# A change to a kernel

A Trainium2 kernel in raw Bass. Each change is traced through the code before it is run; then its result is given, and at the end why.

## The inputs

From the reference program:

~~~python
D_MODEL = 1024
BATCH = 1
SEQ = 256
DEPTH = 2
CONV_CH = D_MODEL // 2
CONV_WIDTH = 31
NSA_HEADS = 8
NSA_KV_HEADS = 2
HEAD_DIM = (D_MODEL // 2) // NSA_HEADS
CMP_BLOCK = 32
CMP_STRIDE = 16
CMP_HIDDEN = 256
SEL_BLOCK = 64
SEL_TOP_N = 16
WINDOW = 512
Q_BLOCK = 128
FORCE_SCORE = 1e4
SHORT_CONV_WIDTH = 3
MEM_LEN = 256
XA_HEADS = 4
XA_HEAD_DIM = D_MODEL // XA_HEADS
N_GROUPS = 4
EXPERTS_PER_GROUP = 8
N_EXPERTS = N_GROUPS * EXPERTS_PER_GROUP
EXPERT_HIDDEN = D_MODEL // 2
EXPERT_TOP_K = 2
DISPATCH_ROWS = 256
DN_ALPHA = (2 * DEPTH) ** 0.25
DN_BETA = (8 * DEPTH) ** -0.25
LN_EPS = 1e-5
NEG_INF = -1e30
KV_COLS = NSA_KV_HEADS * HEAD_DIM
EVEN_SPLIT_SIZES = (CONV_CH, CONV_CH, NSA_HEADS * HEAD_DIM, KV_COLS, KV_COLS, KV_COLS, KV_COLS, KV_COLS, KV_COLS, 3 * NSA_HEADS)
EVEN_IN_COLS = sum(EVEN_SPLIT_SIZES)
kernel_name = 'hybrid_conformer_nsa_shortconv_hmoe'
~~~

The reference program's inputs, by name, type and shape:

~~~text
x: float32 [1, 256, 1024]
mem: float32 [1, 256, 1024]
mem_wk: float32 [1024, 1024]
mem_wv: float32 [1024, 1024]
ev_w_in: float32 [1, 1024, 2328]
ev_conv_w: float32 [1, 31, 512]
ev_conv_b: float32 [1, 512]
ev_cnorm_g: float32 [1, 512]
ev_cnorm_b: float32 [1, 512]
ev_cmp_pe_k: float32 [1, 32, 64]
ev_cmp_w1_k: float32 [1, 2048, 256]
ev_cmp_w2_k: float32 [1, 256, 64]
ev_cmp_pe_v: float32 [1, 32, 64]
ev_cmp_w1_v: float32 [1, 2048, 256]
ev_cmp_w2_v: float32 [1, 256, 64]
ev_w_out: float32 [1, 1024, 1024]
od_w_in: float32 [1, 1024, 3072]
od_conv_w: float32 [1, 3, 1024]
od_w_out: float32 [1, 1024, 1024]
ln_mix_g: float32 [2, 1024]
ln_mix_b: float32 [2, 1024]
xa_wq: float32 [2, 1024, 1024]
xa_wo: float32 [2, 1024, 1024]
ln_xa_g: float32 [2, 1024]
ln_xa_b: float32 [2, 1024]
moe_wg: float32 [2, 1024, 4]
moe_bg: float32 [2, 4]
moe_we: float32 [2, 1024, 4, 8]
moe_be: float32 [2, 4, 8]
moe_w1: float32 [2, 32, 1024, 512]
moe_w3: float32 [2, 32, 1024, 512]
moe_w2: float32 [2, 32, 512, 1024]
ln_ffn_g: float32 [2, 1024]
ln_ffn_b: float32 [2, 1024]
~~~

## The kernel

This version passes the check below. Parts that the changes do not touch are left out, as marked.

~~~python
from contextlib import ExitStack
import concourse.bass as bass
from concourse import mybir
F32 = mybir.dt.float32
BF16 = mybir.dt.bfloat16
U32 = mybir.dt.uint32
I32 = mybir.dt.int32
ACT = mybir.ActivationFunctionType
ALU = mybir.AluOpType
AX = mybir.AxisListType.X
P = 128
D = 1024
S = 256
TT = S // P
KC = D // P
DEPTH = 2
# ... lines 17 to 21 left out
HD = (D // 2) // HEADS
CMP_STRIDE = 16
NCMP = (S - 32) // CMP_STRIDE + 1
XH = 4
# ... lines 26 to 35 stand in the diff
GELU_A = 0.044715
GELU_B = 0.7978845608028654
LN_COUNT = 3 * DEPTH
C_CB, C_CG, C_CN, C_OD, C_PK, C_PV, C_ALL = 0, 4, 8, 12, 36, 52, 68
class Steps:
    def __init__(self, eng, sem):
        self.eng, self.sem, self.n = eng, sem, 0
    def mark(self, ins):
        ins.then_inc(self.sem, 1)
        self.n += 1
        return self.n
    def wait(self, n=None):
        self.eng.wait_ge(self.sem, self.n if n is None else n)
    def do(self, ins):
        self.mark(ins)
        self.wait()
def program(nc, T, out):
    ctx = ExitStack()
    with ctx:
        def sb(name, shape, dt=F32):
            return ctx.enter_context(nc.sbuf_tensor(name, shape, dt))
        def sem(name):
            return ctx.enter_context(nc.semaphore(name))
        ring = sb("ring", [P, RING, 4096])
# ... lines 60 to 64 left out
        mem_kT = sb("mem_kT", [P, KC, S])
        mem_v = sb("mem_v", [P, TT, D])
        gb = sb("gb", [P, 2, D])
# ... lines 68 to 74 stand in the diff
        probT = sb("probT", [P, 2, 2, TT, S])
        z = prob[:, 0:1, :, :].rearrange("p o a (b s) -> p (o a) b s", b=2)
        ghid, gtmp = probT[0:64, 0, 0, 0, :], probT[0:64, 0, 0, 1, :]
# ... lines 78 to 86 left out
        ident = sb("ident", [P, P])
# ... lines 88 to 95 left out
        zero16 = sb("zero16", [P, 512], BF16)
        half = sb("half", [P, TT])
        iota = sb("iota", [P, CAP])
        eps = sb("eps", [P, 1])
        round_caps = sb("round_caps", [P, ROUNDS - 1])
# ... lines 101 to 112 left out
        ohg = sb("ohg", [P, TT, NG])
        esel = sb("esel", [P, TT, 8])
        etmp = sb("etmp", [P, TT, NG, EPG])
# ... lines 116 to 126 stand in the diff
            for names, sizes in shapes:
                n = 1
                for x_ in sizes:
                    n *= x_
                v_ = flat[:, at:at + n]
                at += n
                if len(sizes) > 1:
# ... lines 134 to 148 stand in the diff
        mv = sb("mv", [P, TT, 2])
        rstd = sb("rstd", [P, TT, 1])
        esum = sb("esum", [P, TT, NG])
        vare = sb("vare", [P, TT, 1])
        banks = [ctx.enter_context(nc.psum_tensor(f"bank{i}", [P, 512], F32)) for i in range(8)]
        loaded = [sem(f"loaded{i}") for i in range(RING)]
# ... lines 155 to 197 left out
        rounds_ready = sem("rounds_ready")
        held_over = sem("held_over")
        shift_done = [sem(f"shift_done{L}") for L in range(DEPTH)]
        class Family:
            def __init__(self, name):
                self.w1_used = sem(f"{name}_w1_used")
                self.hid_done = sem(f"{name}_hid_done")
# ... lines 205 to 211 stand in the diff
                self.y_done = sem(f"{name}_y_done")
                self.y_ready = sem(f"{name}_y_ready")
                self.scattered = sem(f"{name}_scattered")
                self.disp_built = sem(f"{name}_disp_built")
                self.disp_gated = sem(f"{name}_disp_gated")
                self.gather_done = sem(f"{name}_gather_done")
                self.gathered = sem(f"{name}_gathered")
        main = Family("first")
        over = [Family(f"more{L}") for L in range(DEPTH)]
        slot_of, slot_uses, slot_last = {}, [0] * RING, [None] * RING
        order = []
        bank_of, fills, rotation = {}, [0] * 8, [0]
        moe_base = []
        def slot(key):
            return ring[:, slot_of[key][0], :]
        def wait_loaded(eng, key):
            s, n = slot_of[key]
            eng.wait_ge(loaded[s], 16 * n)
        def claim(pe, key, bank=None):
            b = rotation[0] if bank is None else bank
            if bank is None:
                rotation[0] = (b + 1) % 8
            if fills[b]:
                pe.wait_ge(bank_drained[b], fills[b])
            fills[b] += 1
            bank_of[key] = (b, fills[b])
            return banks[b]
        def filled(ins, key):
            ins.then_inc(bank_filled[bank_of[key][0]], 1)
        def wait_filled(eng, key):
            b, n = bank_of[key]
            eng.wait_ge(bank_filled[b], n)
            return banks[b]
        def drained(ins, key):
            ins.then_inc(bank_drained[bank_of[key][0]], 1)
# ... lines 247 to 256 stand in the diff
        def _(sp):
            at = [0]
            def load(key, dst_view, src):
                s = at[0] % RING
                at[0] += 1
                last = slot_last[s]
                if last is not None:
                    sp.wait_ge(last[0], last[1])
# ... lines 265 to 268 left out
                sp.dma_start(dst_view(ring[:, s, :]), src).then_inc(loaded[s], 16)
# ... lines 270 to 275 left out
            sp.dma_start(x[:, :, :], T["x"][0].rearrange("(t p) d -> p t d", p=P)).then_inc(x_loaded, 16)
            load_cols("av", T["ev_w_in"][0], 0)
            load_cols("ag", T["ev_w_in"][0], 512)
            sp.dma_start(rows1[0:TAPS * CC, :], T["ev_conv_w"][0].rearrange("j (c p) -> (j c) p", p=P)).then_inc(rows_loaded, 16)
            for c, n in ((C_CB, "ev_conv_b"), (C_CG, "ev_cnorm_g"), (C_CN, "ev_cnorm_b")):
                sp.dma_start(rows2[c:c + CC, :], T[n][0].rearrange("(c p) -> c p", p=P)).then_inc(rows_loaded, 16)
            sp.dma_start(rows2[C_OD:C_OD + 24, :], T["od_conv_w"][0].rearrange("j (c p) -> (j c) p", p=P)).then_inc(rows_loaded, 16)
            for c, n in ((C_PK, "ev_cmp_pe_k"), (C_PV, "ev_cmp_pe_v")):
                sp.dma_start(rows2[c:c + 16, :], T[n][0].rearrange("(j l) d -> j (l d)", l=2)).then_inc(rows_loaded, 16)
            sp.dma_start(gb[:, :, :], T["mem"][0].rearrange("(t p) d -> p t d", p=P)).then_inc(mem_loaded, 16)
# ... lines 286 to 289 left out
            load_cols("mk1", T["mem_wk"], 512)
            for b, n in enumerate(("ev_cmp_w1_k", "ev_cmp_w1_v")):
                load(f"c{b}", lambda r: r.rearrange("p (j n) -> p j n", j=16),
                     T[n][0].rearrange("(j p) n -> p j n", p=P))
            load_cols("mv0", T["mem_wv"], 0)
# ... lines 295 to 301 stand in the diff
                    load_out("wo_mix0a", T["ev_w_out"][0], 0)
                    load_out("wo_mix0b", T["ev_w_out"][0], 512)
                else:
                    for h in range(2):
                        for part, c0 in (("c", D), ("h", 2 * D), ("b", 0)):
# ... lines 307 to 309 left out
                for h in range(2):
                    load_cols(f"xq{L}{h}", T["xa_wq"][L], 512 * h)
                for h in range(2):
                    load_out(f"xo{L}{'ab'[h]}", T["xa_wo"][L], 512 * h)
# ... lines 314 to 338 stand in the diff
                sp.dma_start(out[0, t * P:(t + 1) * P, :], x[:, t, :]).then_inc(stored, 16)
            sp.wait_ge(stored, 16 * TT)
        @block.tensor
        def _(pe):
            mm = nc.tensor.matmul
# ... lines 344 to 351 left out
            def transposed(key, src):
                for t in range(TT):
                    for h in range(2):
                        ps = claim(pe, (key, t, h))
                        if key[0] == "n" and h == 0:
                            if t == 1 or key[1] % 3 == 2:
                                keep_warm(ps, (20, 10)[t])
                            pe.wait_ge(n_ready, 2 * key[1] + t + 1)
# ... lines 360 to 577 left out
            for L in range(DEPTH):
# ... lines 579 to 652 left out
                for t in range(TT):
                    for h in range(2):
                        wait_drained(pe, (("n", 3 * L + 1), t, h))
                    for k in range(KC):
                        ins = mm(ps[:, t * 64:t * 64 + NG + NE], xT[:, k, t * P:(t + 1) * P], wr[:, L, k, :],
                                 start=(k == 0), stop=(k == KC - 1))
                filled(ins, ("lg", L))
                acc = []
                for t in range(TT):
                    for h in range(2):
                        acc.append(claim(pe, ("f", 3 * L + 2, t, h), bank=2 * t + h))
                for a in acc:
                    mm(a[:, :], zero16[:, 0:P], zero16[:, :], start=True, stop=False, skip_group_check=True)
                rotation[0] = 4
                ps = claim(pe, ("pos", L))
                keep_warm(ps, 15)
                pe.wait_ge(mask_ready, L + 1)
                mm(ps[:, 0:NE], tri[:, :], mask[:, 0, :], start=True, stop=True)
                mm(ps[:, NE:2 * NE], tri[:, :], mask[:, 1, :], start=True, stop=False)
                mm(ps[:, NE:2 * NE], ones[:, :], mask[:, 0, :], start=False, stop=True)
                mm(ps[:, 64:64 + NE], ones[:, :], mask[:, 0, :], start=True, stop=False)
                filled(mm(ps[:, 64:64 + NE], ones[:, :], mask[:, 1, :], start=False, stop=True), ("pos", L))
                pe.wait_ge(bank_drained[7], fills[7])
                keep_warm(banks[7], 6)
# ... lines 677 to 783 stand in the diff
                    transposed(("n", 3 * L + 2), x)
        def gain_bias(eng, ops, st, i, t):
            eng.wait_ge(gb_loaded, 32 * (i + 1))
            if i < LN_COUNT - 1:
                for h in range(2):
                    wait_filled(eng, (("n", i), t, h))
            else:
                eng.wait_ge(n_ready, 2 * i + t + 1)
            st.do(ops.tensor_tensor(x[:, t, :], x[:, t, :], gb[:, 0, :], ALU.mult))
            ops.tensor_tensor(x[:, t, :], x[:, t, :], gb[:, 1, :], ALU.add).then_inc(x_ready[t], 1)
        def norm_dve(st, v, i):
            if i == 0:
                v.wait_ge(small_loaded, 16 * 12)
            def stats(t):
                if i:
                    v.wait_ge(x_ready[t], i)
                for h in range(2):
                    key = ("f", i, t, h)
                    ps = wait_filled(v, key)
                    xx = x[:, t, h * 512:(h + 1) * 512]
                    drained(nc.vector.scalar_tensor_tensor(out=xx, in0=xx, scalar=ALPHA, in1=ps[:, :], op0=ALU.mult, op1=ALU.add), key)
                    wait_drained(v, key)
                    st.mark(nc.vector.bn_stats(out=bn[:, t, h, :], in_=xx))
                st.wait()
                nc.vector.bn_aggr(out=mv[:, t, :], in_=bn[:, t, :, :].rearrange("p a b -> p (a b)")).then_inc(ln_stats, 1)
            def plain(t):
                v.wait_ge(ln_rstd, 2 * i + t + 1)
                nc.vector.tensor_scalar(x[:, t, :], x[:, t, :], mv[:, t, 0:1], rstd[:, t, :], ALU.subtract, ALU.mult).then_inc(n_ready, 1)
            def to_xT(t):
# ... lines 813 to 818 left out
                drained(nc.vector.tensor_tensor(o, o, lngT[:, i, 1, 4:8].unsqueeze(2).to_broadcast([P, 4, P]), ALU.add), (("n", i), t, 1))
# ... lines 820 to 832 left out
        def norm_act(a, i):
            for t in range(TT):
                ps = wait_filled(a, (("n", i), t, 0))
                for k in range(4):
                    ins = nc.scalar.activation(xT[:, k, t * P:(t + 1) * P], ps[:, k * P:(k + 1) * P], ACT.Identity,
                                               scale=lngT[:, i, 0, k:k + 1], bias=lngT[:, i, 1, k:k + 1])
                drained(ins, (("n", i), t, 0))
        @block.vector
        def _(v):
            st = Steps(v, dve_step)
            tt, ts, stt, cp = nc.vector.tensor_tensor, nc.vector.tensor_scalar, nc.vector.scalar_tensor_tensor, nc.vector.tensor_copy
            nc.vector.memset(zero16[:, :], 0.0).then_inc(zero_ready, 1)
# ... lines 845 to 852 stand in the diff
                for h in range(2):
                    if h:
                        ps = wait_filled(v, (("x",), t, h))
                        drained(cp(xT[:, 4 * h:4 * h + 4, t * P:(t + 1) * P], ps[:, :].rearrange("p (k s) -> p k s", k=4)), (("x",), t, h))
            ps = wait_filled(v, ("cols",))
            ts(cw[:, 0:TAPS * CC], ps[:, 0:TAPS * CC], 0.5, None, ALU.mult)
            drained(cp(cols[:, :], ps[:, P:P + C_ALL]), ("cols",))
            wait_drained(v, ("cols",))
            for c in range(CC):
                v.wait_ge(sig_ready, c + 1)
                ps = banks[bank_of[("a", c)][0]]
                drained(stt(out=aT[:, c, PAD:PAD + S], in0=scr[:, c % 2, :], scalar=1.0, in1=ps[:, 0:S], op0=ALU.add, op1=ALU.mult), ("a", c))
            for t in range(TT):
                ps = wait_filled(v, (("mem",), t, 1))
                drained(cp(memT[:, 4:8, t * P:(t + 1) * P], ps[:, :].rearrange("p (k s) -> p k s", k=4)), (("mem",), t, 1))
# ... lines 868 to 877 left out
            for k in range(TAPS):
                for c in range(CC):
                    w = cw[:, k * CC + c:k * CC + c + 1]
                    src = aT[:, c, k:k + S]
# ... lines 882 to 989 left out
            for L in range(DEPTH):
# ... lines 991 to 1054 left out
                tt(rs[:, 2, :], top[:, :, 1, 1], top[:, :, 1, 0], ALU.subtract).then_inc(eexp_in, 1)
# ... lines 1056 to 1062 left out
                for t in range(TT):
                    ins = tt(mk[:, t, :, :], ohg[:, t, :].unsqueeze(2).to_broadcast([P, NG, EPG]),
                             esel[:, t, :].unsqueeze(1).to_broadcast([P, NG, EPG]), ALU.mult)
# ... lines 1066 to 1093 stand in the diff
                st.do(tt(rs[:, 4, :], rs[:, 4, :], rs[:, 1, :], ALU.mult))
                st.do(nc.vector.reciprocal(rs[:, 4, :], rs[:, 4, :]))
                st.do(tt(rs[:, 5, :], rs[:, 4, :], rs[:, 3, :], ALU.mult))
# ... lines 1097 to 1099 left out
                v.wait_ge(mask_ready, L + 1)
                st.do(tt(esel[:, :, :], e01[:, 0, :, :], e01[:, 1, :, :], ALU.add))
                for t in range(TT):
# ... lines 1103 to 1165 stand in the diff
            st = Steps(a, act_step)
            act, cp = nc.scalar.activation, nc.scalar.copy
            for t in range(TT):
                ps = wait_filled(a, (("x",), t, 0))
                drained(cp(xT[:, 0:4, t * P:(t + 1) * P], ps[:, :].rearrange("p (k s) -> p k s", k=4)), (("x",), t, 0))
            for c in range(CC):
# ... lines 1172 to 1174 left out
                act(scr[:, c % 2, :], ps[:, S:2 * S], ACT.Tanh, scale=0.5).then_inc(sig_ready, 1)
            for t in range(TT):
                ps = wait_filled(a, (("mem",), t, 0))
                drained(cp(memT[:, 0:4, t * P:(t + 1) * P], ps[:, :].rearrange("p (k s) -> p k s", k=4)), (("mem",), t, 0))
            a.wait_ge(consts_ready, 2)
            cp(causal16[:, :], causal[:, :])
            cp(ident16[:, :], ident[:, :]).then_inc(masks16_ready, 1)
            for j in range(2):
                ps = wait_filled(a, ("q", j))
                drained(nc.scalar.mul(qT[:, 2 * j:2 * j + 2, :], ps[:, :].rearrange("p (c s) -> p c s", c=2), HD ** -0.5), ("q", j))
# ... lines 1185 to 1252 left out
            for L in range(DEPTH):
# ... lines 1254 to 1265 left out
                def xexps(h):
# ... lines 1267 to 1272 left out
                    drained(act(prob[:, h % 2, 1, 0:S], ps[:, S:2 * S], ACT.Exp, bias=stat[:, o + 1:o + 2], accum_out=stat[:, o + 3:o + 4]), ("xs", L, h))
                def evac_xo(h):
                    ps = wait_filled(a, ("xo", L, h))
                    drained(cp(oT[:, 2 * h:2 * h + 2, :], ps[:, :].rearrange("p (c s) -> p c s", c=2)), ("xo", L, h))
# ... lines 1277 to 1285 left out
                for t in range(TT):
                    ins = act(esum[:, t, :], g8[:, t, 0:NG], ACT.Exp, bias=rs[:, 0, t:t + 1], accum_out=rs[:, 1, t:t + 1])
                    if t == 0:
                        st.mark(ins)
                ins.then_inc(gexp, 1)
# ... lines 1291 to 1321 stand in the diff
        def _(g):
            st = Steps(g, pool_step)
            ms, sel = nc.gpsimd.memset, nc.gpsimd.affine_select
            st.do(ms(ident[:, :], 0.0))
# ... lines 1326 to 1328 left out
            def small(dst, src):
                g.dma_start(dst, src).then_inc(small_loaded, 16)
# ... lines 1331 to 1335 left out
            for m in range(2):
                for s, n in enumerate(("ln_mix", "ln_xa", "ln_ffn")):
                    dst = lngT[:, :, m, :].rearrange("p (l s) k -> p s l k", s=3)[:, s, :, :]
                    g.dma_start(dst, T[f"{n}_{'gb'[m]}"].rearrange("l (p k) -> p l k", k=KC)).then_inc(small_loaded, 16)
            g.dma_start(rbias[:, :, 0:NG], T["moe_bg"].unsqueeze(0).to_broadcast([P, DEPTH, NG])).then_inc(bias_loaded, 16)
            g.dma_start(rbias[:, :, NG:NG + NE], T["moe_be"].rearrange("l g e -> l (g e)").unsqueeze(0).to_broadcast([P, DEPTH, NE])).then_inc(bias_loaded, 16)
# ... lines 1342 to 1393 left out
~~~

## The check

Each version is built for the chip and then run in the instruction-level simulator with its race detector on. The run must end, and the outputs must be finite and agree with the reference within bounds. A version can fail by a data race, a semaphore race, a deadlock, NaN or inf, wrong values, a read of memory that it has not written, or a refusal by the build. The simulator fills memory that was never written with NaN and refuses most reads of bytes that still belong to an earlier tile.

## Change 1, to the kernel above

~~~diff
--- before.py
+++ after.py
@@ -26,10 +26,12 @@
 NG = 4
 EPG = 8
 NE = NG * EPG
-CAP = 64
-PAIRS = NE // 2
+CAP = 32
+Q = 4
 ROUNDS = S // CAP
 RING = 6
+SETS = RING // 3
+TURNS = NE // SETS
 ALPHA = (2 * DEPTH) ** 0.25
 EPS = 1e-5
 NEG = -1e30
@@ -68,7 +70,7 @@
         qT = sb("qT", [P, CC, S])
         aT = sb("aT", [P, CC, PAD + S])
         kT = sb("kT", [P, 2, 2 * S])
-        xgT = kT[:, :, :].rearrange("p a b -> p (a b)").rearrange("p (k s) -> p k s", k=KC)
+        xgT = kT[:, :, :].rearrange("p a b -> p (a b)")[:, 0:KC * CAP].rearrange("p (k s) -> p k s", k=KC)
         blocks = sb("blocks", [P, 2, 16, 2, 16])
         v_sb = sb("v_sb", [P, TT, 2, P])
         prob = sb("prob", [P, 2, 2, 2 * S])
@@ -116,11 +118,11 @@
         e01 = sb("e01", [P, 2, TT, EPG])
         rs = sb("rs", [P, 8, TT])
         mask = sb("mask", [P, TT, NE])
-        place = sb("place", [P, TT, NE + 2])
-        gate = sb("gate", [P, TT, NE + 2])
-        counts = sb("counts", [P, 4, PAIRS])
-        rounds = sb("rounds", [P, PAIRS, 2], I32)
-        shifted = sb("shifted", [P, TT, 2])
+        place = sb("place", [P, TT, NE])
+        gate = sb("gate", [P, TT, NE])
+        counts = sb("counts", [P, 4, NE])
+        rounds = sb("rounds", [P, NE, 2], I32)
+        shifted = sb("shifted", [P, TT, 1])
         def carve(t, shapes):
             flat = t[:].rearrange({3: "p a b -> p (a b)", 4: "p a b c -> p (a b c)", 5: "p a b c d -> p (a b c d)"}[len(t.shape)])
             at, found = 0, []
@@ -134,15 +136,15 @@
                     v_ = v_.rearrange(f"p ({names}) -> p {names}", **dict(zip(names.split(), sizes)))
                 found.append(v_)
             return found
-        hid, hidT, th, u512 = carve(probT, [("n", (512,)), ("c s", (4, P)), ("n", (512,)), ("n", (512,))])
+        hid, hidT, th, glu = carve(probT, [("n", (P,)), ("c s", (4, CAP)), ("n", (P,)), ("n", (P,))])
         y, comb, disp, dispg = carve(prob, [
-            ("n", (D,)),
+            ("n", (D // Q,)),
             ("n", (S,)),
-            ("t e s", (TT, 2, CAP)),
-            ("t e s", (TT, 2, CAP))])
-        more_disp, more_dispg = carve(blocks, [("t e s", (TT, 2, CAP)), ("t e s", (TT, 2, CAP))])
-        (more_xgT,) = carve(qT, [("k s", (KC, P))])
-        (more_y,) = carve(aT, [("n", (D,))])
+            ("t s", (TT, CAP)),
+            ("t q s", (TT, Q, CAP))])
+        more_disp, more_dispg = carve(blocks, [("t s", (TT, CAP)), ("t q s", (TT, Q, CAP))])
+        (more_xgT,) = carve(qT, [("k s", (KC, CAP))])
+        (more_y,) = carve(aT, [("n", (D // Q,))])
         more_comb = scr[:, 0, :]
         u = sb("u", [P, S])
         bn = sb("bn", [P, TT, 2, 6])
@@ -205,7 +207,6 @@
                 self.tanh_done = sem(f"{name}_tanh_done")
                 self.glu_done = sem(f"{name}_glu_done")
                 self.hidden_ready = sem(f"{name}_hidden_ready")
-                self.hidT_done = sem(f"{name}_hidT_done")
                 self.hidT_ready = sem(f"{name}_hidT_ready")
                 self.comb_done = sem(f"{name}_comb_done")
                 self.comb_ready = sem(f"{name}_comb_ready")
@@ -247,10 +248,10 @@
         def wait_drained(eng, key):
             b, n = bank_of[key]
             eng.wait_ge(bank_drained[b], n)
-        def load_rounds(eng, pair):
-            at_ = rounds[0:1, bass.ds(pair, 1), :] if not isinstance(pair, int) else rounds[0:1, pair:pair + 1, :]
+        def load_rounds(eng, e):
+            at_ = rounds[0:1, bass.ds(e, 1), :] if not isinstance(e, int) else rounds[0:1, e:e + 1, :]
             n = eng.value_load(at_[:, 0, 0:1], min_val=0, max_val=ROUNDS - 1)
-            before = eng.value_load(at_[:, 0, 1:2], min_val=0, max_val=8)
+            before = eng.value_load(at_[:, 0, 1:2], min_val=0, max_val=TT * S // CAP)
             return n, before
         block = ctx.enter_context(nc.Block())
         @block.sync
@@ -295,7 +296,7 @@
             load_cols("mv1", T["mem_wv"], 512)
             PARTS = (("moe_w1", "w1_used"), ("moe_w3", "hid_done"), ("moe_w2", "y_done"))
             def expert_weights(name, L, i, j):
-                w = T[name][L].rearrange("(i j) a b -> i j a b", j=2)[i, j]
+                w = T[name][L].rearrange("(i j) a b -> i j a b", j=SETS)[i, j]
                 return w.rearrange("(p k) n -> p (k n)", p=P)
             for L in range(DEPTH):
                 if L == 0:
@@ -314,25 +315,27 @@
                 for s in range(RING):
                     if slot_last[s] is not None:
                         sp.wait_ge(slot_last[s][0], slot_last[s][1])
-                    sp.dma_start(ring[:, s, :], expert_weights(PARTS[s // 2][0], L, 0, s % 2)).then_inc(loaded[s], 16)
+                    sp.dma_start(ring[:, s, :], expert_weights(PARTS[s % 3][0], L, 0, s // 3)).then_inc(loaded[s], 16)
                 moe_base.append(list(slot_uses))
                 sp.wait_ge(rounds_ready, L + 1)
-                with sp.Fori(1, PAIRS) as i:
-                    n, before = load_rounds(sp, i - 1)
-                    for s in range(RING):
-                        if s % 2 == 0:
+                e0 = L * NE
+                with sp.Fori(1, TURNS) as i:
+                    for j in range(SETS):
+                        n, before = load_rounds(sp, i * SETS + (j - SETS))
+                        for m in range(3):
                             with sp.If(n > 0):
-                                sp.wait_ge((over[L].w1_used, over[L].hid_done, over[L].y_done)[s // 2], before + n)
+                                sp.wait_ge((over[L].w1_used, over[L].hid_done, over[L].y_done)[m], before + n)
                                 sp.sem_inc(held_over, 1)
-                            sp.wait_ge((main.w1_used, main.hid_done, main.y_done)[s // 2], i + L * PAIRS)
-                        sp.dma_start(ring[:, s, :], expert_weights(PARTS[s // 2][0], L, i, s % 2)).then_inc(loaded[s], 16)
-                n, before = load_rounds(sp, PAIRS - 1)
-                with sp.If(n > 0):
-                    sp.wait_ge(over[L].scattered, before + n)
-                    sp.sem_inc(held_over, 1)
+                            sp.wait_ge((main.w1_used, main.hid_done, main.y_done)[m], i * SETS + (e0 + j - SETS + 1))
+                            sp.dma_start(ring[:, 3 * j + m, :], expert_weights(PARTS[m][0], L, i, j)).then_inc(loaded[3 * j + m], 16)
+                for j in range(SETS):
+                    n, before = load_rounds(sp, NE - SETS + j)
+                    with sp.If(n > 0):
+                        sp.wait_ge(over[L].scattered, before + n)
+                        sp.sem_inc(held_over, 1)
                 for s in range(RING):
-                    slot_uses[s] += PAIRS
-                    slot_last[s] = ((main.w1_used, main.hid_done, main.y_done)[s // 2], (L + 1) * PAIRS)
+                    slot_uses[s] += TURNS
+                    slot_last[s] = ((main.w1_used, main.hid_done, main.y_done)[s % 3], e0 + NE - SETS + s // 3 + 1)
                 at[0] = 0
             for t in reversed(range(TT)):
                 sp.wait_ge(x_ready[t], LN_COUNT)
@@ -677,107 +680,94 @@
                 for b in range(4, 7):
                     pe.wait_ge(bank_drained[b], fills[b])
                 rotation[0] = 4
-                b1, b3 = banks[4:6]
-                bY = banks[6:8]
+                bX, b1, b3, bY = banks[4:8]
+                qs = [slice(q * CAP, (q + 1) * CAP) for q in range(Q)]
                 def gather(fam, d):
+                    for t in range(TT):
+                        for q in range(Q):
+                            w = D // Q
+                            ins = mm(bX[qs[q], 0:w], d[:, t, :], x[:, t, q * w:(q + 1) * w], start=(t == 0), stop=(t == TT - 1))
+                    ins.then_inc(fam.gather_done, 1)
+                def hidden(fam, m, slot_, xg):
+                    w = ring[:, slot_, :].rearrange("p (k n) -> p k n", k=KC)
                     for k in range(KC):
-                        for t in range(TT):
-                            src = x[:, t, :].rearrange("p (q k) -> p k q", k=KC)[:, k, :]
-                            ins = mm(bY[k // 4][:, (k % 4) * P:(k % 4 + 1) * P], src, d[:, t, :, :].rearrange("p e s -> p (e s)"),
-                                     start=(t == 0), stop=(t == TT - 1))
-                        if k % 4 == 3:
-                            ins.then_inc(fam.gather_done, 1)
-                def hidden(fam, m, xg):
-                    for k in range(KC):
-                        for j in range(2):
-                            w = ring[:, 2 * m + j, :].rearrange("p (k n) -> p k n", k=KC)
-                            ins = mm((b1, b3)[m][j * CAP:(j + 1) * CAP, :], xg[:, k, j * CAP:(j + 1) * CAP], w[:, k, :],
+                        for q in range(Q):
+                            ins = mm((b1, b3)[m][qs[q], 0:P], xg[:, k, :], w[:, k, q * P:(q + 1) * P],
                                      start=(k == 0), stop=(k == KC - 1))
                     ins.then_inc((fam.w1_used, fam.hid_done)[m], 1)
                 def turn(fam, dg):
+                    for t in range(TT):
+                        ins = nc.tensor.transpose(bX[:, S + t * P:S + (t + 1) * P], dg[:, t, :, :].rearrange("p q s -> p (q s)"), ident[:, :])
+                    ins.then_inc(fam.comb_done, 1)
+                def results(fam, slot_):
+                    w = ring[:, slot_, :].rearrange("p (c n) -> p c n", c=4)
+                    n = D // Q
                     for c in range(4):
-                        ins = nc.tensor.transpose(b1[:, c * P:(c + 1) * P], hid[:, :].rearrange("p (q c) -> p c q", c=4)[:, c, :], ident[:, :])
-                    ins.then_inc(fam.hidT_done, 1)
-                    for t in range(TT):
-                        ins = nc.tensor.transpose(b3[:, t * P:(t + 1) * P], dg[:, t, :, :].rearrange("p e s -> p (e s)"), ident[:, :])
-                    ins.then_inc(fam.comb_done, 1)
-                def results(fam):
-                    for c in range(4):
-                        for h in range(2):
-                            for j in range(2):
-                                w = ring[:, 4 + j, :].rearrange("p (c n) -> p c n", c=4)
-                                ins = mm(bY[h][j * CAP:(j + 1) * CAP, :], hidT[:, c, j * CAP:(j + 1) * CAP],
-                                         w[:, c, h * 512:(h + 1) * 512], start=(c == 0), stop=(c == 3))
+                        for q in range(Q):
+                            ins = mm(bY[qs[q], 0:n], hidT[:, c, :], w[:, c, q * n:(q + 1) * n], start=(c == 0), stop=(c == 3))
                     ins.then_inc(fam.y_done, 1)
                 def scatter(fam, cb, yy):
-                    for t in range(TT):
-                        for h in range(2):
-                            ins = mm(acc[2 * t + h][:, :], cb[:, t * P:(t + 1) * P], yy[:, h * 512:(h + 1) * 512],
-                                     start=False, stop=False, skip_group_check=True)
+                    for q, t in ((0, 0), (2, 0), (1, 1), (3, 1), (1, 0), (3, 0), (0, 1), (2, 1)):
+                        n = D // Q
+                        ins = mm(acc[2 * t + q // 2][:, (q % 2) * n:(q % 2 + 1) * n], cb[qs[q], t * P:(t + 1) * P], yy[qs[q], :],
+                                 start=False, stop=False, skip_group_check=True)
                     ins.then_inc(fam.scattered, 1)
-                p0 = L * PAIRS
-                g0 = L * (PAIRS + 1)
+                e0 = L * NE
                 for t in range(TT):
                     pe.wait_ge(x_ready[t], 3 * L + 2)
-                pe.wait_ge(main.disp_built, p0 + 1)
+                pe.wait_ge(main.disp_built, e0 + 1)
                 gather(main, disp)
-                def pair(i, last):
-                    n1 = i + (L * PAIRS + 1)
-                    pe.wait_ge(main.gathered, i * 2 + 2 * (p0 + 1))
-                    for m in range(2):
-                        for j in range(2):
-                            s = 2 * m + j
-                            pe.wait_ge(loaded[s], (i + (moe_base[L][s] + 1)) * 16)
-                        if m == 1:
-                            pe.wait_ge(main.comb_ready, i + (g0 + 1))
-                        hidden(main, m, xgT)
-                    pe.wait_ge(main.y_ready, i + (g0 + 1))
+                def expert(i, j, last):
+                    e = i * SETS + j
+                    n1 = i * SETS + (e0 + j + 1)
+                    ready = [(i + (moe_base[L][3 * j + m] + 1)) * 16 for m in range(3)]
+                    pe.wait_ge(main.gathered, n1)
+                    pe.wait_ge(loaded[3 * j], ready[0])
+                    hidden(main, 0, 3 * j, xgT)
+                    pe.wait_ge(loaded[3 * j + 1], ready[1])
+                    hidden(main, 1, 3 * j + 1, xgT)
+                    pe.wait_ge(main.disp_gated, n1)
+                    turn(main, dispg)
                     if not last:
-                        pe.wait_ge(main.disp_built, i + (p0 + 2))
+                        pe.wait_ge(main.disp_built, n1 + 1)
                         gather(main, disp)
-                    pe.wait_ge(main.hidden_ready, n1)
-                    pe.wait_ge(main.disp_gated, i + (p0 + 1))
-                    turn(main, dispg)
+                    pe.wait_ge(loaded[3 * j + 2], ready[2])
+                    pe.wait_ge(main.hidT_ready, n1)
+                    results(main, 3 * j + 2)
+                    pe.wait_ge(main.comb_ready, n1)
+                    pe.wait_ge(main.y_ready, n1)
                     scatter(main, comb, y)
-                    for s in (4, 5):
-                        pe.wait_ge(loaded[s], (i + (moe_base[L][s] + 1)) * 16)
-                    pe.wait_ge(main.hidT_ready, n1)
-                    if not last:
-                        pe.wait_ge(main.gathered, i * 2 + 2 * (p0 + 2))
-                    results(main)
                     pe.wait_ge(rounds_ready, L + 1)
-                    n, before = load_rounds(pe, i)
-                    with pe.Fori(0, ROUNDS - 1) as q:
-                        with pe.If(n > q):
-                            fam = over[L]
-                            k1 = before + q + 1
-                            pe.wait_ge(main.y_ready, i + (g0 + 2))
-                            pe.wait_ge(main.comb_ready, i + (g0 + 2))
-                            pe.wait_ge(fam.disp_built, k1)
-                            gather(fam, more_disp)
-                            pe.wait_ge(fam.gathered, k1 * 2)
-                            hidden(fam, 0, more_xgT)
-                            hidden(fam, 1, more_xgT)
-                            pe.wait_ge(fam.hidden_ready, k1)
-                            pe.wait_ge(fam.disp_gated, k1)
-                            turn(fam, more_dispg)
-                            pe.wait_ge(fam.hidT_ready, k1)
-                            results(fam)
-                            pe.wait_ge(fam.y_ready, k1)
-                            pe.wait_ge(fam.comb_ready, k1)
-                            scatter(fam, more_comb, more_y)
-                with pe.Fori(0, PAIRS - 1) as i:
-                    pair(i, False)
-                pair(PAIRS - 1, True)
-                pe.wait_ge(main.y_ready, g0 + PAIRS + 1)
-                pe.wait_ge(main.comb_ready, g0 + PAIRS + 1)
+                    n, before = load_rounds(pe, e)
+                    with pe.If(n > 0):
+                        with pe.Fori(0, ROUNDS - 1) as r:
+                            with pe.If(n > r):
+                                fam = over[L]
+                                k1 = before + r + 1
+                                if not last:
+                                    pe.wait_ge(main.gathered, n1 + 1)
+                                pe.wait_ge(fam.disp_built, k1)
+                                gather(fam, more_disp)
+                                pe.wait_ge(fam.gathered, k1)
+                                hidden(fam, 0, 3 * j, more_xgT)
+                                hidden(fam, 1, 3 * j + 1, more_xgT)
+                                pe.wait_ge(fam.disp_gated, k1)
+                                turn(fam, more_dispg)
+                                pe.wait_ge(fam.hidT_ready, k1)
+                                results(fam, 3 * j + 2)
+                                pe.wait_ge(fam.comb_ready, k1)
+                                pe.wait_ge(fam.y_ready, k1)
+                                scatter(fam, more_comb, more_y)
+                            pe.nop()
+                        pe.nop()
+                with pe.Fori(0, TURNS - 1) as i:
+                    for j in range(SETS):
+                        expert(i, j, False)
+                for j in range(SETS):
+                    expert(TURNS - 1, j, j == SETS - 1)
                 for t in range(TT):
                     for h in range(2):
                         a = acc[2 * t + h][:, :]
-                        ins = mm(a, comb[:, t * P:(t + 1) * P], y[:, h * 512:(h + 1) * 512], start=False, stop=False,
-                                 skip_group_check=True)
-                        if t == TT - 1 and h == 1:
-                            ins.then_inc(main.scattered, 1)
                         filled(mm(a, zero16[:, 0:P], zero16[:, :], start=False, stop=True, skip_group_check=True),
                                ("f", 3 * L + 2, t, h))
                 if L + 1 < DEPTH:
@@ -845,8 +835,6 @@
             nc.vector.memset(aT[:, :, 0:PAD], 0.0)
             nc.vector.memset(blocks[:, :, :, :, :], 0.0)
             nc.vector.memset(g8[:, :, :], NEG)
-            nc.vector.memset(place[:, :, NE:NE + 2], -1.0)
-            nc.vector.memset(gate[:, :, NE:NE + 2], 0.0)
             st.do(nc.vector.memset(pc[:, :, :, :], 0.0))
             zeros_set = st.n
             for t in range(TT):
@@ -1066,28 +1054,29 @@
                     if t == 0:
                         st.mark(ins)
                 ins.then_inc(mask_ready, 1)
-                def place_of(t_, pair):
-                    return t_[:, :, bass.ds(pair * 2, 2)] if not isinstance(pair, int) else t_[:, :, 2 * pair:2 * pair + 2]
+                def place_of(t_, e):
+                    return t_[:, :, bass.ds(e, 1)] if not isinstance(e, int) else t_[:, :, e:e + 1]
                 def build(fam, d, places):
-                    return tt(d, iota[:, :].unsqueeze(1).unsqueeze(1).to_broadcast([P, TT, 2, CAP]),
-                              places.unsqueeze(3).to_broadcast([P, TT, 2, CAP]), ALU.is_equal).then_inc(fam.disp_built, 1)
-                def weight(fam, d, dg, pair):
-                    tt(dg, d, place_of(gate, pair).unsqueeze(3).to_broadcast([P, TT, 2, CAP]), ALU.mult).then_inc(fam.disp_gated, 1)
-                def take(fam, xg, h):
-                    cp(xg[:, 4 * h:4 * h + 4, :], banks[6 + h][:, :].rearrange("p (k s) -> p k s", k=4)).then_inc(fam.gathered, 1)
+                    return tt(d, iota[:, :].unsqueeze(1).to_broadcast([P, TT, CAP]),
+                              places.to_broadcast([P, TT, CAP]), ALU.is_equal).then_inc(fam.disp_built, 1)
+                def weight(fam, d, dg, e):
+                    tt(dg, d.unsqueeze(2).to_broadcast([P, TT, Q, CAP]),
+                       place_of(gate, e).unsqueeze(3).to_broadcast([P, TT, Q, CAP]), ALU.mult).then_inc(fam.disp_gated, 1)
+                def take(fam, xg):
+                    nc.vector.transpose(xg, banks[4][:, 0:S].rearrange("p (q k) -> p k q", k=KC)).then_inc(fam.gathered, 1)
                 def silu_in(fam):
-                    stt(out=u512, in0=th, scalar=1.0, in1=banks[4][:, :], op0=ALU.add, op1=ALU.mult).then_inc(fam.glu_done, 1)
+                    stt(out=glu, in0=th, scalar=1.0, in1=banks[5][:, 0:P], op0=ALU.add, op1=ALU.mult).then_inc(fam.glu_done, 1)
                 def glu_out(fam):
-                    stt(out=hid, in0=u512, scalar=0.5, in1=banks[5][:, :], op0=ALU.mult, op1=ALU.mult).then_inc(fam.hidden_ready, 1)
-                nc.vector.memset(comb, 0.0).then_inc(main.comb_ready, 1)
-                nc.vector.memset(y, 0.0).then_inc(main.y_ready, 1)
+                    stt(out=hid, in0=glu, scalar=0.5, in1=banks[6][:, 0:P], op0=ALU.mult, op1=ALU.mult).then_inc(fam.hidden_ready, 1)
+                def turn(fam):
+                    nc.vector.transpose(hidT, hid.rearrange("p (q c) -> p c q", c=4)).then_inc(fam.hidT_ready, 1)
                 ps = wait_filled(v, ("pos", L))
                 pv = ps[:, 0:2 * NE].rearrange("p (t e) -> p t e", t=TT)
                 st.do(stt(out=place[:, :, 0:NE], in0=pv, scalar=1.0, in1=mask[:, :, :], op0=ALU.add, op1=ALU.mult))
                 st.do(ts(place[:, :, 0:NE], place[:, :, 0:NE], -1.0, None, ALU.add))
-                p0 = L * PAIRS
+                e0 = L * NE
                 build(main, disp, place_of(place, 0))
-                drained(nc.vector.tensor_reduce(counts[:, 0, :], ps[:, 64:64 + NE].rearrange("p (i j) -> p i j", j=2), AX, ALU.max), ("pos", L))
+                drained(cp(counts[:, 0, :], ps[:, 64:64 + NE]), ("pos", L))
                 v.wait_ge(gexp, L + 1)
                 v.wait_ge(eexp, L + 1)
                 st.do(ts(rs[:, 4, :], rs[:, 3, :], 1.0, None, ALU.add))
@@ -1103,63 +1092,71 @@
                     st.mark(tt(gate[:, t, 0:NE].rearrange("p (g e) -> p g e", g=NG), ohg[:, t, :].unsqueeze(2).to_broadcast([P, NG, EPG]),
                                esel[:, t, :].unsqueeze(1).to_broadcast([P, NG, EPG]), ALU.mult))
                 st.wait()
-                v.wait_ge(main.disp_built, p0 + 1)
+                v.wait_ge(main.disp_built, e0 + 1)
                 weight(main, disp, dispg, 0)
-                for h in range(2):
-                    v.wait_ge(main.gather_done, 2 * p0 + h + 1)
-                    take(main, xgT, h)
+                v.wait_ge(main.gather_done, e0 + 1)
+                take(main, xgT)
+                v.wait_ge(main.disp_gated, e0 + 1)
+                build(main, disp, place_of(place, 1))
                 wait_drained(v, ("pos", L))
                 st.do(ts(counts[:, 1, :], counts[:, 0, :], float(CAP), None, ALU.is_gt))
-                for r_ in (2, 3):
+                for r_ in range(2, ROUNDS):
                     st.do(stt(out=counts[:, 1, :], in0=counts[:, 0, :], scalar=float(r_ * CAP), in1=counts[:, 1, :], op0=ALU.is_gt, op1=ALU.add))
                 st.do(nc.vector.tensor_copy(rounds[:, :, 0], counts[:, 1, :]))
                 a_, b_ = 1, 2
-                for step in (1, 2, 4, 8):
+                for step in (1, 2, 4, 8, 16):
                     st.mark(cp(counts[:, b_, 0:step], counts[:, a_, 0:step]))
-                    st.do(tt(counts[:, b_, step:PAIRS], counts[:, a_, step:PAIRS], counts[:, a_, 0:PAIRS - step], ALU.add))
+                    st.do(tt(counts[:, b_, step:NE], counts[:, a_, step:NE], counts[:, a_, 0:NE - step], ALU.add))
                     a_, b_ = b_, (3 if a_ == 1 else a_)
                 st.mark(nc.vector.memset(rounds[:, 0, 1:2], 0))
-                cp(rounds[:, 1:PAIRS, 1], counts[:, a_, 0:PAIRS - 1]).then_inc(rounds_ready, 1)
+                cp(rounds[:, 1:NE, 1], counts[:, a_, 0:NE - 1]).then_inc(rounds_ready, 1)
                 v.wait_ge(rounds_ready, L + 1)
-                def pair(i, last):
-                    n1 = i + (L * PAIRS + 1)
-                    if not last:
-                        v.wait_ge(main.disp_gated, i + (p0 + 1))
-                        v.wait_ge(main.gather_done, i * 2 + 2 * (p0 + 1))
-                        build(main, disp, place_of(place, i + 1))
+                def expert(i, j, left):
+                    e = i * SETS + j
+                    n1 = i * SETS + (e0 + j + 1)
                     v.wait_ge(main.tanh_done, n1)
                     silu_in(main)
                     v.wait_ge(main.glu_done, n1)
+                    v.wait_ge(main.hid_done, n1)
                     glu_out(main)
-                    if not last:
-                        for h in range(2):
-                            v.wait_ge(main.gather_done, i * 2 + (2 * (p0 + 1) + h + 1))
-                            take(main, xgT, h)
+                    v.wait_ge(main.hidden_ready, n1)
+                    turn(main)
+                    if left > 0:
+                        v.wait_ge(main.gather_done, n1 + 1)
+                        take(main, xgT)
                         v.wait_ge(main.comb_done, n1)
-                        v.wait_ge(main.disp_built, i + (p0 + 2))
-                        weight(main, disp, dispg, i + 1)
-                    n, before = load_rounds(v, i)
-                    with v.Fori(0, ROUNDS - 1) as q:
-                        with v.If(n > q):
-                            fam = over[L]
-                            k1 = before + q + 1
-                            v.wait_ge(main.y_done, n1)
-                            ts(shifted[:, :, :], place_of(place, i), round_caps[:, bass.ds(q, 1)], None, ALU.subtract).then_inc(shift_done[L], 1)
-                            v.wait_ge(shift_done[L], k1)
-                            build(fam, more_disp, shifted[:, :, :])
-                            for h in range(2):
-                                v.wait_ge(fam.gather_done, k1 * 2 - 1 + h)
-                                take(fam, more_xgT, h)
-                            v.wait_ge(fam.disp_built, k1)
-                            weight(fam, more_disp, more_dispg, i)
-                            v.wait_ge(fam.disp_gated, k1)
-                            v.wait_ge(fam.tanh_done, k1)
-                            silu_in(fam)
-                            v.wait_ge(fam.glu_done, k1)
-                            glu_out(fam)
-                with v.Fori(0, PAIRS - 1) as i:
-                    pair(i, False)
-                pair(PAIRS - 1, True)
+                        v.wait_ge(main.disp_built, n1 + 1)
+                        weight(main, disp, dispg, e + 1)
+                    if left > 1:
+                        v.wait_ge(main.disp_gated, n1 + 1)
+                        build(main, disp, place_of(place, e + 2))
+                    n, before = load_rounds(v, e)
+                    with v.If(n > 0):
+                        with v.Fori(0, ROUNDS - 1) as r:
+                            with v.If(n > r):
+                                fam = over[L]
+                                k1 = before + r + 1
+                                ts(shifted[:, :, :], place_of(place, e), round_caps[:, bass.ds(r, 1)], None, ALU.subtract).then_inc(shift_done[L], 1)
+                                v.wait_ge(shift_done[L], k1)
+                                build(fam, more_disp, shifted[:, :, :])
+                                v.wait_ge(fam.disp_built, k1)
+                                weight(fam, more_disp, more_dispg, e)
+                                v.wait_ge(fam.gather_done, k1)
+                                take(fam, more_xgT)
+                                v.wait_ge(fam.tanh_done, k1)
+                                silu_in(fam)
+                                v.wait_ge(fam.glu_done, k1)
+                                v.wait_ge(fam.hid_done, k1)
+                                glu_out(fam)
+                                v.wait_ge(fam.hidden_ready, k1)
+                                turn(fam)
+                            v.nop()
+                        v.nop()
+                with v.Fori(0, TURNS - 1) as i:
+                    for j in range(SETS):
+                        expert(i, j, 2)
+                for j in range(SETS):
+                    expert(TURNS - 1, j, SETS - 1 - j)
                 norm_dve(st, v, 3 * L + 2)
         @block.scalar
         def _(a):
@@ -1291,31 +1288,29 @@
                 a.wait_ge(eexp_in, L + 1)
                 act(rs[:, 3, :], rs[:, 2, :], ACT.Exp).then_inc(eexp, 1)
                 def first_half(fam, n1):
-                    a.wait_ge(fam.hid_done, n1)
-                    act(th, banks[4][:, :], ACT.Tanh, scale=0.5).then_inc(fam.tanh_done, 1)
-                def second_half(fam, n1, cb, yy, last=None):
-                    a.wait_ge(fam.hidT_done, n1)
-                    cp(hidT[:, :, :], banks[4][:, :].rearrange("p (c s) -> p c s", c=4)).then_inc(fam.hidT_ready, 1)
+                    a.wait_ge(fam.w1_used, n1)
+                    act(th, banks[5][:, 0:P], ACT.Tanh, scale=0.5).then_inc(fam.tanh_done, 1)
+                def second_half(fam, n1, cb, yy):
                     a.wait_ge(fam.comb_done, n1)
-                    if last is not None:
-                        a.wait_ge(fam.scattered, last)
-                    cp(cb, banks[5][:, 0:S]).then_inc(fam.comb_ready, 1)
+                    cp(cb, banks[4][:, S:2 * S]).then_inc(fam.comb_ready, 1)
                     a.wait_ge(fam.y_done, n1)
-                    for h in range(2):
-                        ins = cp(yy[:, h * 512:(h + 1) * 512], banks[6 + h][:, :])
-                    ins.then_inc(fam.y_ready, 1)
-                g0 = L * (PAIRS + 1)
-                with a.Fori(0, PAIRS) as i:
-                    n1 = i + (L * PAIRS + 1)
-                    first_half(main, n1)
-                    second_half(main, n1, comb, y, i + (g0 + 1))
-                    a.wait_ge(rounds_ready, L + 1)
-                    n, before = load_rounds(a, i)
-                    with a.Fori(0, ROUNDS - 1) as q:
-                        with a.If(n > q):
-                            k1 = before + q + 1
-                            first_half(over[L], k1)
-                            second_half(over[L], k1, more_comb, more_y)
+                    cp(yy, banks[7][:, 0:D // Q]).then_inc(fam.y_ready, 1)
+                e0 = L * NE
+                with a.Fori(0, TURNS) as i:
+                    for j in range(SETS):
+                        n1 = i * SETS + (e0 + j + 1)
+                        first_half(main, n1)
+                        second_half(main, n1, comb, y)
+                        a.wait_ge(rounds_ready, L + 1)
+                        n, before = load_rounds(a, i * SETS + j)
+                        with a.If(n > 0):
+                            with a.Fori(0, ROUNDS - 1) as r:
+                                with a.If(n > r):
+                                    k1 = before + r + 1
+                                    first_half(over[L], k1)
+                                    second_half(over[L], k1, more_comb, more_y)
+                                a.nop()
+                            a.nop()
                 if L + 1 < DEPTH:
                     norm_act(a, 3 * L + 2)
         @block.gpsimd
~~~

### Trace

1. Hunks in order.
   - Constants: CAP 64→32, Q=4, SETS=2, TURNS=16, so ROUNDS=8.
   - `xgT` shrinks to 8×32 columns of `kT`. `place`, `gate`, `counts`, `rounds` and `shifted` become per expert.
   - Carves: `hid`, `hidT`, `th`, `glu` in `probT`; `y`, `comb`, `disp`, `dispg` in `prob`; the `more_*` tiles in `blocks`, `qT`, `aT`.
   - Semaphore `hidT_done` is removed. `load_rounds` takes an expert.
   - SP: ring slot 3j+m for set j, part m.
   - PE: bank 4 is `bX` (gather in columns 0:256, transposed weights in 256:512), bank 5 `b1`, bank 6 `b3`, bank 7 `bY`.
   - DVE: 32×32 transposes replace PE transposes and copies; `build` and `weight` move.
   - ACT: tanh waits `w1_used`; the `scattered` wait is removed.

2. Carves. `probT` has 2·2·2·256 = 2048 floats and 4×128 = 512 are used. `prob` has 2048, and 256+256+64+256 = 832 are used. `blocks` has 1024, and 64+256 are used. All fit.

3. Does the gather layout match the weights? `bX[32q+s, f]` holds x column 256q+f for slot s. The view "p (q k) -> p k q" gives f = 8q'+k. The block transpose puts column 256q+8q'+k = 8p+k at partition p = 32q+q'. Weights use "(p k) n -> p (k n)", row 8p+k, which matches. For `hidT`, column 128q+4q''+c = 4p+c, which matches "(p c)" rows of w2. Output starts 0/32/64/96 are legal column tiles. The Trainium skill (VectorE) confirms 32×32 blocks; it does not give a dtype limit.

4. Do start flags clear each other? In `gather`, t is outer and q inner, with start at t=0. Each q has its own quadrant, and has_written is cleared per bank × quadrant. `hidden` and `results` follow the same pattern. The transposes overwrite columns 256:512 only after the gather has been taken. No sum is open when a bit is cleared.

5. Ring counts. At i=1, j=0, m=0, SP waits `main.w1_used` ≥ 2+(e0+0−2+1) = e0+1, expert 0's use of slot 0. At i=15, j=1 the wait is e0+30, expert 29, the previous user of set 1. PE waits `(i + moe_base + 1)*16`: base+1 at i=0, base+16 at i=15. `slot_last` for set 1 is e0+31+1 = e0+32. All agree.

6. Dispatch indices. The prologue builds experts 0 and 1. The loop at i=14, j=1 has e=29 and builds 31. Then e=30 has left=1 and weights 31; e=31 has left=0. Nothing indexes past 31. For deadlock: PE's turn n1 needs `disp_gated` n1, produced one expert earlier; `results` needs `hidT_ready` n1, which DVE raises before waiting for `gather_done` n1+1. No cycle appears.

7. Reuse of main tiles.
   - `xgT`: DVE waits `hid_done` n1 before the next `take`.
   - `disp`: rebuilt after `gather_done` n1+1 and `disp_gated` n1+1.
   - `dispg`: rewritten after `comb_done` n1.
   - `hidT`: rewritten after `hid_done` n1+1, and PE places that after `results` n1.
   - `comb`: without the `scattered` wait, `comb_done` n1 still follows scatter n1−1 in PE order, and the skill's PSUM page says matmuls complete in program order.
   
   These are ordered.

8. Bank 4 within one expert. PE does
   `turn(main, dispg)` → `bX[:, S + t * P:...]`, then `comb_done`;
   `pe.wait_ge(main.disp_built, n1 + 1)`;
   `gather(main, disp)` → `bX[qs[q], 0:w]`.
   ACT does `a.wait_ge(fam.comb_done, n1)` and `cp(cb, banks[4][:, S:2 * S])`. Does anything hold the gather until that copy ends? For expert 0, `disp_built` e0+2 comes from the prologue, so it does not depend on ACT's copy. PE's wait on `comb_ready` n1 stands below, after `results`. So nothing orders them: ACT reads columns 256:512 of bank 4 on all four quadrants while eight matmuls write columns 0:256 of the same bank and quadrants.

9. Are disjoint columns a defence? No. The skill's PSUM page says any two engines on one bank × quadrant collide whether or not the columns are disjoint, reads included, and asks for a semaphore by bank. A middle trip, e=10, is alike: build 11 was queued during expert 9. Also DVE's `take` n1+1 reads bank 4 columns 0:256 after `gather_done` n1+1 without waiting for `comb_ready` n1, so DVE and ACT reads can meet too. The old code kept comb in bank 5 and gather in banks 6 and 7, with `y_ready` waited on before the gather.

10. Banks 5, 6, 7. Tanh on bank 5 starts at `w1_used` while PE writes bank 6: different banks. `silu_in` waits `tanh_done`. `glu_out` waits `hid_done`. The next hidden on bank 5 waits `gathered` n1+1, which is after both DVE reads. Bank 7 is refilled only after `y_ready` n1. These close.

11. Scatter row tiles. The order (0,0),(2,0),(1,1),(3,1),(1,0)... visits acc banks 0,1,2,3,0,1,2,3, so neighbouring matmuls use different banks. The fifth, row tile 1 into bank 0, follows the third on the same row tile. The page's row-tile collision is made unlikely rather than excluded; this stays secondary.

12. Overflow rounds. DVE for k1: `build`, then `weight(fam, more_disp, more_dispg, e)`, and only then `gather_done` k1. Can turn(k1−1) still be reading `more_dispg`? In round k1−1 DVE last waited on PE for `hid_done` k1−1, and PE issues `turn` after that increment. Neither `comb_done` nor `gather_done` k1 is awaited before `weight`. So the write in round k1 is unordered with PE's read in round k1−1 when one expert has n ≥ 2, i.e. more than 64 tokens. Between experts, the next expert's main `hid_done` intervenes. In the old code `take` preceded `weight` and supplied the order. This depends on routing.

13. Prefix sums: steps 1..16 cover 32 entries; a_,b_ rotate among rows 1, 2, 3, which is in range. `before` ≤ 512/32 = 16, matching its max.

14. Weighing. Arithmetic, layouts and counters hold. Step 8 is met first: from expert 0 of layer 0 on, PE's prefetching gather and ACT's weight copy share bank 4 with no order, and a signal on `comb_done` releases ACT just as PE goes on. Step 12 is a second unordered pair, only for crowded experts. The forecast is a data race by bank conflict; the remaining doubt is whether the detector counts disjoint columns of one bank.

Verdict before the run: it fails with a data race (chance of passing: 40 in 100).

### Result

The version failed with a data race.

~~~text
PsumBankConflict: PSUM bank conflict (core 0): Activation READ(bank4) and the earlier PE WRITE(bank4) both use PSUM bank 4, partitions 0-31, and nothing orders them: the earlier instruction is PE instruction #879 and engine Activation is only synchronized with PE instructions through #874.
Prior Instruction I-1699 :  PE Matmult out=[dt.float32@bank4_set:[[512, 32], [1, 256]]] in=[dt.float32@x_set+1024:[[2048, 128], [1, 256]], dt.float32@prob_set+544:[[2048, 128], [1, 32]]] start_tensor_calc=False stop_tensor_calc=True tile_size=(128, 32) tile_position=(0, 0) 
Current Instruction I-6410 : ACT TensorCopy wait:S[first_comb_done]>=R[Activation_tmp_6405] out=[dt.float32@prob_set+256:[[2048, 128], [1, 256]]] in=[dt.float32@bank4_set+256:[[512, 128], [1, 256]]]  update:S[first_comb_ready]++1
~~~

## Trying a fix

Step 8 found it: PE #879, expert 1's t=1, q=0 gather, meets ACT's I-6410 `comb` copy in bank 4; `first_comb_done` covers PE only through #874. Moving PE's `comb_ready` wait above `gather` also settles step 9's readers. Step 12's `more_dispg` needs `gather_done` before `weight`.

~~~diff
--- before.py
+++ after.py
@@ -729,4 +729,5 @@
                     pe.wait_ge(main.disp_gated, n1)
                     turn(main, dispg)
+                    pe.wait_ge(main.comb_ready, n1)
                     if not last:
                         pe.wait_ge(main.disp_built, n1 + 1)
@@ -735,5 +736,4 @@
                     pe.wait_ge(main.hidT_ready, n1)
                     results(main, 3 * j + 2)
-                    pe.wait_ge(main.comb_ready, n1)
                     pe.wait_ge(main.y_ready, n1)
                     scatter(main, comb, y)
@@ -1141,6 +1141,6 @@
                                 build(fam, more_disp, shifted[:, :, :])
                                 v.wait_ge(fam.disp_built, k1)
+                                v.wait_ge(fam.gather_done, k1)
                                 weight(fam, more_disp, more_dispg, e)
-                                v.wait_ge(fam.gather_done, k1)
                                 take(fam, more_xgT)
                                 v.wait_ge(fam.tanh_done, k1)
~~~

Every gather now follows ACT's last read of bank 4, and DVE's `take` follows that gather. ACT's copy needs only `w1_used` and `comb_done`, both raised earlier by PE, so no cycle forms. An overflow gather needs `disp_built`, not `disp_gated`, so the moved wait can end; its completion follows the previous `turn`. Counts and space are unchanged. The remaining doubt is a hidden fault in the later transposes, scatter or left-out setup of `round_caps`. Chance of passing: 83 in 100.

The patched version failed with a data race.

~~~text
PsumBankConflict: PSUM bank conflict (core 0): PE WRITE(bank0) and the earlier PE WRITE(bank0) both use PSUM bank 0, partitions 0-31, and nothing orders them: the earlier instruction is PE instruction #899 and engine PE is only synchronized with PE instructions through #898. PSUM collision: two Tensor Engine matmuls from different row tiles (stationary operands at SBUF partitions 0 and 32, tiling mode 32x128) write the same PSUM bank quadrant (partitions 0-127 and 0-127) without ordering. The PE array runs different row tiles of one tiling mode concurrently; on trn2 this is NRT error 1004 (PSUM_COLLISION) at 4 or more fp32 columns per matmul and silently wrong sums at 1-2 columns. Order the two with a semaphore wait, or put them on different banks. (neuron-cc's scheduler fences such pairs, in a pass concourse does not run; Tile serializes the accesses to each PSUM bank.)
[cut]
~~~

### A second try, on top of the first

The first fault is gone; another that it hid now shows, the collision which step 11 left as unlikely. Expert 1's gather is #875 to #882, `results` makes 16 matmuls, #883 to #898, and `y_ready` covers those. So #899 is the first `scatter` matmul, (0, 0), on row tile 0 of bank 0. By the code's order, the fifth, (1, 0), writes that bank from partition 32; the message is cut before its instruction lines. The change's `for q, t in` line spaces such pairs without ordering them. The second four repeat the banks of the first four, each from another row tile, so one PE wait on the fourth's completion mends all four banks. Between scatters `y_ready` already orders. `half_scattered` serves main and overflow rounds; `scattered` keeps its counts.

~~~diff
--- before.py
+++ after.py
@@ -214,4 +214,5 @@
                 self.y_ready = sem(f"{name}_y_ready")
                 self.scattered = sem(f"{name}_scattered")
+                self.half_scattered = sem(f"{name}_half_scattered")
                 self.disp_built = sem(f"{name}_disp_built")
                 self.disp_gated = sem(f"{name}_disp_gated")
@@ -707,6 +708,9 @@
                             ins = mm(bY[qs[q], 0:n], hidT[:, c, :], w[:, c, q * n:(q + 1) * n], start=(c == 0), stop=(c == 3))
                     ins.then_inc(fam.y_done, 1)
-                def scatter(fam, cb, yy):
-                    for q, t in ((0, 0), (2, 0), (1, 1), (3, 1), (1, 0), (3, 0), (0, 1), (2, 1)):
+                def scatter(fam, count, cb, yy):
+                    for at_, (q, t) in enumerate(((0, 0), (2, 0), (1, 1), (3, 1), (1, 0), (3, 0), (0, 1), (2, 1))):
+                        if at_ == 4:
+                            ins.then_inc(fam.half_scattered, 1)
+                            pe.wait_ge(fam.half_scattered, count)
                         n = D // Q
                         ins = mm(acc[2 * t + q // 2][:, (q % 2) * n:(q % 2 + 1) * n], cb[qs[q], t * P:(t + 1) * P], yy[qs[q], :],
@@ -737,5 +741,5 @@
                     results(main, 3 * j + 2)
                     pe.wait_ge(main.y_ready, n1)
-                    scatter(main, comb, y)
+                    scatter(main, n1, comb, y)
                     pe.wait_ge(rounds_ready, L + 1)
                     n, before = load_rounds(pe, e)
@@ -758,5 +762,5 @@
                                 pe.wait_ge(fam.comb_ready, k1)
                                 pe.wait_ge(fam.y_ready, k1)
-                                scatter(fam, more_comb, more_y)
+                                scatter(fam, k1, more_comb, more_y)
                             pe.nop()
                         pe.nop()
~~~

The first four matmuls hit four different banks; the wait then covers them before any bank is met from a second row tile. Main counts run on through both layers as `n1` does, and overflow counts start per layer as `k1` does, so the wait can end. Three semaphores replace the three `hidT_done` ones. Remaining risks are the closing `zero16` matmuls, in another tiling mode on the same banks, and faults in paths not yet reached, such as overflow. Chance of passing: 80 in 100.

The patched version passed the check.

The pass confirms that ordering bank 4 and the scatter's row tiles meets the check; the patched version was not run on a chip. Both waits cure their faults. They give up the gather's overlap with ACT's copy and let the scatter's second half start only after its first half has completed. The `gather_done` swap mends the fault of step 12, but no run tested it alone, and whether overflow rounds ran is not shown.

## Why change 1 failed

The skill's PSUM page decides the first fault: two engines on one bank × quadrant need an order, whichever columns they use. On a chip such an overlap raises `PSUM_COLLISION` and corrupts reads. Before the change the transposed weights lay in bank 5, `hidden` for its second part waited for `comb_ready` before refilling it, and the gather used banks 6 and 7 after `y_ready`.

The second fault has a rule of its own on that page: PE matmuls from different row tiles of one tiling mode must not write one bank × quadrant at the same time, and software has to keep them apart. Issue order does not do so, nor do three matmuls on other banks in between; a wait on the earlier one's completion does. The older `scatter` used all 128 partitions of `cb` as stationary rows, so it had a single row tile. The change cut it into slices of 32 partitions, `cb[qs[q], ...]`, and sent two of them into each `acc` bank. A chip can be harmed here as well, where two such matmuls overlap: the page gives error 1004 at four or more fp32 columns per matmul, and these have 256.

The trace in hindsight. Step 8 decided the first run, and step 9 rightly refused disjoint columns as a defence. The result settles step 14's doubt: the checker counts disjoint columns of one bank. Step 9's meeting of `take` with ACT's read was not reported by itself and goes away with the earlier `comb_ready` wait.

Step 11 saw the second fault and weighed it too lightly. Spacing the row tiles out is no order, and the checker refuses the pair as soon as the first fault is mended. Step 14 counted only step 12 as a second unordered pair and left this one out.

Step 12's fault, which needs more than 64 tokens for one expert, is real by the code. No run reported it.

To carry over. When a change puts two products into one PSUM bank, check that the accesses of any two engines to the same quadrants of it are ordered, reads included, since conflicts count by bank × quadrant rather than by column. Here the writer of the second product has to wait for the reader of the first. When a change cuts a matmul into row tiles, check as well that a wait covering the first one's completion, or an explicit drain, stands between two row tiles of one tiling mode that write one bank × quadrant.
